# A change to a kernel

A Trainium2 kernel in Tile. Each change is traced through the code before it is run; then its result is given, and at the end why.

## The inputs

From the reference program:

~~~python
D_MODEL = 1024
BATCH = 1
SEQ = 1024
DEPTH = 2
N_HEADS = 16
N_KV_HEADS = 2
HEAD_DIM = 64
GROUP = N_HEADS // N_KV_HEADS
ROT_DIM = HEAD_DIM // 4
ROPE_THETA = 500000.0
WINDOW = 128
BLOCK = 128
CONV_CH = D_MODEL // 2
CONV_WIDTH = 31
D_FF = -(-(8 * D_MODEL) // (3 * 256)) * 256
EPS = 1e-6
Q_W = N_HEADS * HEAD_DIM
KV_W = N_KV_HEADS * HEAD_DIM
IN_W = Q_W + 2 * KV_W + 2 * CONV_CH + 2 * D_MODEL
SPLITS = tuple(int(s) for s in np.cumsum([Q_W, KV_W, KV_W, CONV_CH, CONV_CH, D_MODEL])[:])
kernel_name = "hybrid_swa_sink_conformer_gated"
_drawn_inputs = setup_inputs
def setup_inputs(seed: int = 0) -> dict:
    key = jax.random.key(seed)
    ks = jax.random.split(key, 16)
    f32 = jnp.float32
    def nrm(k, shape, scale):
        return jax.random.normal(k, shape, f32) * scale
    return {
        "x": nrm(ks[0], (BATCH, SEQ, D_MODEL), 1.0),
        "norm_mix": 1.0 + nrm(ks[1], (DEPTH, D_MODEL), 0.02),
        "w_in": nrm(ks[2], (DEPTH, D_MODEL, IN_W), D_MODEL ** -0.5),
        "q_norm": 1.0 + nrm(ks[3], (DEPTH, HEAD_DIM), 0.02),
        "k_norm": 1.0 + nrm(ks[4], (DEPTH, HEAD_DIM), 0.02),
        "sinks": nrm(ks[5], (DEPTH, N_HEADS), 0.5),
        "conv_w": nrm(ks[6], (DEPTH, CONV_WIDTH, CONV_CH), CONV_WIDTH ** -0.5),
        "conv_b": nrm(ks[7], (DEPTH, CONV_CH), 0.02),
        "conv_ln_g": 1.0 + nrm(ks[8], (DEPTH, CONV_CH), 0.02),
        "conv_ln_b": nrm(ks[9], (DEPTH, CONV_CH), 0.02),
        "w_conv_out": nrm(ks[10], (DEPTH, CONV_CH, D_MODEL), CONV_CH ** -0.5),
        "w_out": nrm(ks[11], (DEPTH, D_MODEL, D_MODEL), D_MODEL ** -0.5),
        "norm_ffn": 1.0 + nrm(ks[12], (DEPTH, D_MODEL), 0.02),
        "w_gate_up": nrm(ks[13], (DEPTH, D_MODEL, 2 * D_FF), D_MODEL ** -0.5),
        "w_down": nrm(ks[14], (DEPTH, D_FF, D_MODEL), D_FF ** -0.5),
    }
def setup_inputs(seed=0):
    import zlib
    import numpy as np
    out = dict(_drawn_inputs(seed))
    spreads = {}
    factors = {'norm_mix': 4.544,
     'q_norm': 8.0,
     'k_norm': 8.0,
     'sinks': 28.707,
     'conv_b': 3.132,
     'conv_ln_g': 5.149,
     'conv_ln_b': 5.727,
     'norm_ffn': 2.893}
    for name, (base, spread) in spreads.items():
        noise = np.random.default_rng([zlib.crc32(name.encode()), seed]).standard_normal(out[name].shape)
        drawn = base * np.exp(spread * noise) if base else spread * noise
        out[name] = __import__('jax').numpy.asarray(drawn.astype(out[name].dtype))
    for name, factor in factors.items():
        out[name] = (out[name] * factor).astype(out[name].dtype)
    return out
~~~

## The kernel

This version passes the check below.

~~~python
import heapq
import itertools
from contextlib import ExitStack
import numpy as np
import concourse.bass as bass
import concourse.tile as tile
from concourse import mybir
from concourse.masks import make_identity
from concourse._compat import with_exitstack
F32 = mybir.dt.float32
F32R = mybir.dt.float32r
U32 = mybir.dt.uint32
AF = mybir.ActivationFunctionType
ALU = mybir.AluOpType
AX = mybir.AxisListType
PSUM = bass.MemoryType.PSUM
DRAM = bass.MemoryType.DRAM
P = 128
T = 1024
D = 1024
DEPTH = 2
KD = D // P
NB = T // P
HD = 64
NH = 16
CC = 4
CW = 31
DFF = 2816
NF = DFF // P
EPS = 1e-6
NEG = -1.0e30
HALF = 512
V_GM = 0
V_GF = 8
V_GQ = 16
V_GK = 17
V_CB = 18
V_LG = 22
V_LB = 26
V_CWT = 30
V_SK = V_CWT + CC * CW
NV = V_SK + NH
W_Q, W_K, W_V, W_U, W_UG, W_GA, W_GB = 0, 8, 9, 10, 14, 18, 26
@with_exitstack
def trunk(ctx, tc, xT, win, wcv, wout, wgu, wdn, vecs, cosT, sinT, outT):
    nc = tc.nc
    def pool(name, bufs=1, space=None, stack=None):
        kw = dict(name=name, bufs=bufs, reuse_waits="tile")
        if space is not None:
            kw["space"] = space
        if space is DRAM:
            kw.pop("reuse_waits")
        return (stack or ctx).enter_context(tc.tile_pool(**kw))
    cst = pool("cst")
    hlp = pool("hl")
    wp = pool("w")
    tp = pool("t")
    sm = pool("sm", 2)
    dp = pool("dp", 1, DRAM)
    psm = pool("psm", 1, PSUM)
    order = ctx.enter_context(tc.manual_schedule(engines=MAN))
    ident = cst.tile([P, P], F32, name="ident")
    make_identity(nc, ident)
    onesD = cst.tile([P, 1], F32, name="onesD")
    nc.gpsimd.memset(onesD, 1.0 / D)
    onesC = cst.tile([P, 1], F32, name="onesC")
    nc.gpsimd.memset(onesC, 1.0 / HALF)
    onesmat = cst.tile([P, P], F32, name="onesmat")
    nc.gpsimd.memset(onesmat, 1.0)
    meanmat = cst.tile([P, P], F32, name="meanmat")
    nc.gpsimd.memset(meanmat, 1.0 / HALF)
    blk1 = cst.tile([P, 2], F32, name="blk1")
    nc.gpsimd.memset(blk1, 0.0)
    nc.gpsimd.memset(blk1[0:HD, 0:1], 1.0)
    nc.gpsimd.memset(blk1[HD:P, 1:2], 1.0)
    mprev = cst.tile([P, P], F32, name="mprev")
    nc.gpsimd.memset(mprev, 1.0)
    nc.gpsimd.affine_select(out=mprev, in_=mprev, pattern=[[1, P]], compare_op=ALU.is_gt,
                            fill=0.0, base=0, channel_multiplier=-1)
    mneg = cst.tile([P, P], F32, name="mneg")
    nc.gpsimd.memset(mneg, 0.0)
    nc.gpsimd.affine_select(out=mneg, in_=mneg, pattern=[[-1, P]], compare_op=ALU.is_ge,
                            fill=NEG, base=0, channel_multiplier=1)
    mhalf = cst.tile([P, 16], F32, name="mhalf")
    nc.gpsimd.memset(mhalf, -0.5)
    vec = []
    for l in range(DEPTH):
        v = cst.tile([P, NV], F32, name=f"vec{l}")
        nc.scalar.dma_start(v, vecs[l])
        vec.append(v)
    ct = cst.tile([P, T], F32, name="ct")
    nc.scalar.dma_start(ct, cosT)
    st_ = cst.tile([P, T], F32, name="st_")
    nc.scalar.dma_start(st_, sinT)
    wseq = []
    wends = []
    for l in range(DEPTH):
        for j in INPROJ:
            wseq.append((win[l, j], KD * P))
        for i in range(8):
            wseq.append((wcv[l, i], CC * P))
        for e in range(KD):
            wseq.append((wout[l, e], KD * P))
        for group in FGROUPS:
            for f in group:
                wseq.append((wgu[l, f], KD * P))
                wseq.append((wgu[l, NF + f], KD * P))
            prev = FGROUPS[FGROUPS.index(group) - 1] if group[0] else ()
            for f in prev:
                wseq.append((wdn[l, f], D))
        for f in FGROUPS[-1]:
            wseq.append((wdn[l, f], D))
        wends.append(len(wseq))
    raws, ready, given = [], [], [0, 0, 0]
    extra = []
    def next_w():
        while given[2] < len(wseq) and given[2] <= given[0] + (AHEAD2 if extra else AHEAD) + 1:
            src, n = wseq[given[2]]
            raw = wp.tile([P, n], F32, tag="raw", bufs=WRAW, name="raw")
            nc.sync.dma_start(raw, src)
            raws.append(raw)
            given[2] += 1
        while given[1] < len(wseq) and given[1] <= given[0] + (AHEAD2 if extra else AHEAD):
            n = wseq[given[1]][1]
            raw = raws.pop(0)
            more = extra and given[1] < extra[1] and given[1] % 2
            if more:
                wh = extra[0].tile([P, n], F32R, tag="wh2", bufs=2, name="wh2")
                wl = extra[0].tile([P, n], F32R, tag="wl2", bufs=2, name="wl2")
            else:
                wh = wp.tile([P, n], F32R, tag="wh", bufs=WHI, name="wh")
                wl = wp.tile([P, n], F32R, tag="wl", bufs=WLO, name="wl")
            nc.scalar.copy(wh, raw)
            nc.gpsimd.tensor_tensor(out=wl, in0=raw, in1=wh.bitcast(F32), op=ALU.subtract)
            ready.append((wh, wl))
            given[1] += 1
        given[0] += 1
        return ready.pop(0)
    clock = [0]
    events = []
    serial = itertools.count()
    def at(when, fn):
        heapq.heappush(events, (when, next(serial), fn))
    def after(n, fn):
        at(clock[0] + n, fn)
    busy = set()
    turn = [0]
    def when_free(bank, n, fn):
        def go():
            if bank in busy:
                after(0.25, go)
            else:
                fn()
        after(n, go)
    def tick():
        clock[0] += 1
        while events and events[0][0] <= clock[0]:
            heapq.heappop(events)[2]()
    def flush():
        while events:
            heapq.heappop(events)[2]()
    def mm3(ps, w, wc, x, first, last):
        wh, wl = w
        xh, xl = x
        for j, (a, b) in enumerate(((wh, xh), (wh, xl), (wl, xh))):
            for n in range(2):
                sl = slice(n * HALF, (n + 1) * HALF)
                nc.tensor.matmul(ps[:, sl], a[:, wc], b[:, sl],
                                 start=first and j == 0, stop=last and j == 2)
    def pstile(wide=False):
        turn[0] = (turn[0] + 1) % 3 if wide else 0
        if wide and turn[0] == 2:
            return psm.tile([P, 4, 2 * P], F32, tag="S", bufs=1, name="ps").rearrange("p a b -> p (a b)")
        return psm.tile([P, T], F32, tag="ps", bufs=2, name="ps")
    def ps_pT(name):
        return psm.tile([P, HALF], F32, tag="pT", bufs=1, name=name)
    def ps_o(name):
        return psm.tile([P, HALF], F32, tag="po", bufs=1, name=name)
    def dense(xs, wide=False):
        w = next_w()
        ps = pstile(wide)
        n = len(xs)
        for k in range(n):
            mm3(ps, w, slice(k * P, (k + 1) * P), xs[k], k == 0, k == n - 1)
            if k < n - 1:
                tick()
        return ps
    def t4(name):
        return tp.tile([P, T], F32, tag="t4", bufs=T4, name=name)
    def pair(tag_i):
        h = hlp.tile([P, T], F32R, tag="hl", bufs=16, name=f"h{tag_i}")
        l_ = hlp.tile([P, T], F32R, tag="hl", bufs=16, name=f"l{tag_i}")
        return h, l_
    def split_plain(x, i):
        h, l_ = pair(i)
        nc.scalar.copy(h, x)
        nc.vector.tensor_tensor(out=l_, in0=x, in1=h.bitcast(F32), op=ALU.subtract)
        return h, l_
    def split_g(x, g, i):
        h, l_ = pair(i)
        nc.scalar.activation(h, x, AF.Copy, scale=g)
        nc.vector.scalar_tensor_tensor(out=l_, in0=x, scalar=g, in1=h.bitcast(F32),
                                       op0=ALU.mult, op1=ALU.subtract)
        return h, l_
    def sumsq(acc, x, e, first=False, add=None):
        sq = acc if e == 0 else t4("sq")
        if first:
            nc.gpsimd.tensor_tensor(out=sq, in0=x, in1=x, op=ALU.mult)
        else:
            nc.scalar.activation(sq, x, AF.Square)
        if e > 0:
            (add or nc.gpsimd).tensor_tensor(out=acc, in0=acc, in1=sq, op=ALU.add)
    def tokmean(pss, acc, ones):
        for b in range(NB):
            nc.tensor.matmul(pss[:, b:b + 1], acc[:, b * P:(b + 1) * P], ones, start=True, stop=True)
        return pss[:, 0:NB]
    def rsqrt_eps(pss, out):
        tmp = sm.tile([P, NB], F32, tag="rse", name="rse")
        nc.vector.tensor_scalar(out=tmp, in0=pss, scalar1=1.0, scalar2=EPS, op0=ALU.mult, op1=ALU.add)
        nc.gpsimd.tensor_tensor(out=out, in0=tmp, in1=mhalf[:, 0:NB], op=ALU.pow)
        return tmp
    def diag(r):
        dg = t4("dg")
        nc.vector.tensor_tensor(out=dg.rearrange("p (b c) -> p b c", b=NB),
                                in0=ident.unsqueeze(1).broadcast_to([P, NB, P]),
                                in1=r.unsqueeze(2).broadcast_to([P, NB, P]), op=ALU.mult)
        return dg
    def bcast_half(pb, dg, out, n):
        sl = slice(n * HALF, (n + 1) * HALF)
        nc.tensor.matmul(pb, onesmat, dg[:, sl], start=True, stop=True)
        nc.scalar.copy(out[:, sl], pb)
    xsp = None
    for l in range(DEPTH):
        vl = vec[l]
        def V(c, n=1):
            return vl[:, c:c + n]
        acc = t4("acc")
        xs = []
        for e in range(KD):
            if l == 0:
                x = t4("x")
                nc.sync.dma_start(x, xT[e])
            else:
                x = xacc[e]
                nc.sync.dma_start(xsp[e], x)
            xs.append(split_g(x, V(V_GM + e), f"x{e}"))
            sumsq(acc, x, e, l == 0, nc.vector if l == 0 else None)
        if l > 0:
            extra.clear()
            ffn.close()
        mix = ExitStack()
        mp = pool("mp", 1, None, mix)
        e64 = mp.tile([P, NB], F32, name="e64")
        R = mp.tile([P, T], F32, name="R")
        lsum = mp.tile([P, T], F32, name="lsum")
        yd = [dp.tile([P, T], F32, name=f"yd{l}_{c}") for c in range(CC)]
        zd = [dp.tile([P, T], F32, name=f"zd{l}_{c}") for c in range(CC)]
        mA = [dp.tile([P, T], F32, name=f"mA{l}_{i}") for i in range(8)]
        sB = [dp.tile([P, T], F32, name=f"sB{l}_{i}") for i in range(8)]
        att = ExitStack()
        ap_ = pool("ap", 1, None, att)
        rot = ap_.tile([P, T], F32, name="rot")
        nc.gpsimd.memset(rot, 0.0)
        def norm_a():
            rtok = sm.tile([P, NB], F32, tag="rtok", name="rtok")
            msx = rsqrt_eps(tokmean(ps_o("pss"), acc, onesD), rtok)
            nc.vector.tensor_scalar(out=e64, in0=msx, scalar1=HD * EPS, scalar2=None, op0=ALU.mult)
            dg = diag(rtok)
            [when_free('pT', 3 + 2 * n, lambda n=n: bcast_half(ps_pT("pb"), dg, R, n)) for n in range(2)]
        def inproj():
            return dense(xs)
        def rope(src):
            for h in range(2):
                o = h * HD
                nc.sync.dma_start(rot[o:o + 8], src[o + 8:o + 16])
                nc.sync.dma_start(rot[o + 8:o + 16], src[o:o + 8])
            nc.gpsimd.tensor_tensor(out=src, in0=src, in1=ct, op=ALU.mult)
            nc.gpsimd.tensor_tensor(out=rot, in0=rot, in1=st_, op=ALU.mult)
        def headnorm(sq, f):
            pss = ps_o("pssh")
            for b in range(NB):
                nc.tensor.matmul(pss[:, 2 * b:2 * b + 2], sq[:, b * P:(b + 1) * P], blk1,
                                 start=True, stop=True)
            ssb = sm.tile([P, NB, 2], F32, tag="ssb", name="ssb")
            nc.vector.tensor_tensor(out=ssb, in0=pss[:, 0:16].rearrange("p (b h) -> p b h", h=2),
                                    in1=e64.unsqueeze(2).broadcast_to([P, NB, 2]), op=ALU.add)
            nc.gpsimd.tensor_tensor(out=f, in0=ssb.rearrange("p b h -> p (b h)"), in1=mhalf, op=ALU.pow)
            return ssb
        def rope_add(src):
            nc.vector.tensor_tensor(out=src, in0=src, in1=rot, op=ALU.add)
        kh = [ap_.tile([P, T], F32R, name=f"kh{h}") for h in range(2)]
        kl = [ap_.tile([P, T], F32R, name=f"kl{h}") for h in range(2)]
        vv = ap_.tile([P, NB, 2, P], F32R, name="vv")
        def keys(ps):
            k32 = t4("k32")
            nc.scalar.activation(k32, ps, AF.Copy, scale=V(V_GK))
            sq = t4("sqh")
            nc.scalar.activation(sq, ps, AF.Square)
            rope(k32)
            f8 = sm.tile([P, 16], F32, tag="f8", name="f8")
            def norm():
                fk = sm.tile([P, 16], F32, tag="fk", name="fk")
                headnorm(sq, fk)
                nc.vector.tensor_scalar(out=f8, in0=fk, scalar1=8.0, scalar2=None, op0=ALU.mult)
            def turn(g):
                pt = ps_pT("ptk")
                for b in range(4):
                    bb = 4 * g + b
                    nc.tensor.transpose(pt[:, b * P:(b + 1) * P], k32[:, bb * P:(bb + 1) * P], ident)
                kd = t4("kd")
                kdv = kd.rearrange("p (b h) -> p b h", b=8)
                for d in range(2):
                    nc.vector.tensor_tensor(
                        out=kdv[:, :, d * HD:(d + 1) * HD],
                        in0=pt.rearrange("p (b h) -> p b h", b=8),
                        in1=f8[:, 8 * g:8 * g + 8].unsqueeze(2).broadcast_to([P, 8, HD]), op=ALU.mult)
                when_free('po', 3, lambda: back(g, kdv, 0))
                when_free('po', 4, lambda: back(g, kdv, 1))
            def back(g, kdv, h):
                pk = ps_o("pk")
                for b in range(4):
                    nc.tensor.transpose(pk[:, b * P:(b + 1) * P], kdv[:, 2 * b + h, :], ident)
                sl = slice(g * HALF, (g + 1) * HALF)
                nc.scalar.copy(kh[h][:, sl], pk)
                nc.vector.tensor_tensor(out=kl[h][:, sl], in0=pk, in1=kh[h][:, sl].bitcast(F32),
                                        op=ALU.subtract)
            when_free('po', 6, norm)
            after(7, lambda: rope_add(k32))
            when_free('pT', 10, lambda: turn(0))
            when_free('pT', 13, lambda: turn(1))
        def values(ps):
            v32 = t4("v32")
            nc.vector.tensor_tensor(out=v32, in0=ps, in1=R, op=ALU.mult)
            def turn(g):
                pt = ps_pT("ptv")
                for b in range(4):
                    bb = 4 * g + b
                    nc.tensor.transpose(pt[:, b * P:(b + 1) * P], v32[:, bb * P:(bb + 1) * P], ident)
                ptv = pt.rearrange("p (b h d) -> p b h d", b=4, h=2)
                vs = vv[:, 4 * g:4 * g + 4]
                for h in range(2):
                    nc.scalar.copy(vs[:, :, h, 0:HD], ptv[:, :, h, :])
                    nc.vector.tensor_tensor(out=vs[:, :, h, HD:P], in0=ptv[:, :, h, :],
                                            in1=vs[:, :, h, 0:HD].bitcast(F32), op=ALU.subtract)
            when_free('pT', 3, lambda: turn(0))
            when_free('pT', 6, lambda: turn(1))
        held_u = {}
        avals = {}
        def conv_u(c, ps):
            ur = t4("ur")
            nc.vector.tensor_tensor(out=ur, in0=ps, in1=R, op=ALU.mult)
            held_u[c] = ur
        def conv_g(c, ps):
            ug = t4("ug")
            nc.vector.tensor_tensor(out=ug, in0=ps, in1=R, op=ALU.mult)
            nc.scalar.activation(ug, ug, AF.Sigmoid)
            a = ap_.tile([P, T + CW - 1], F32, tag="a", bufs=2, name="a")
            nc.gpsimd.memset(a[:, 0:CW - 1], 0.0)
            nc.gpsimd.tensor_tensor(out=a[:, CW - 1:], in0=held_u.pop(c), in1=ug, op=ALU.mult)
            after(6, lambda: avals.update({c: a}))
        def conv_taps():
            for c in range(CC):
                while c not in avals:
                    yield 0
                a = avals.pop(c)
                w0 = V_CWT + c * CW
                y = ap_.tile([P, T], F32, tag="y", bufs=1, name="y")
                nc.vector.tensor_scalar(out=y, in0=a[:, 0:T], scalar1=V(w0), scalar2=V(V_CB + c),
                                        op0=ALU.mult, op1=ALU.add)
                yield 1
                for j in range(1, CW):
                    nc.vector.scalar_tensor_tensor(out=y, in0=a[:, j:j + T], scalar=V(w0 + j),
                                                   in1=y, op0=ALU.mult, op1=ALU.add)
                    if j == CW - 1:
                        if c == 0:
                            nc.scalar.copy(lsum, y)
                        else:
                            nc.gpsimd.tensor_tensor(out=lsum, in0=lsum, in1=y, op=ALU.add)
                        nc.sync.dma_start(yd[c], y)
                    yield 1
            while True:
                yield 0
        taps = conv_taps()
        conv_done = [0]
        def tap(when):
            if next(taps):
                conv_done[0] += 1
                when += TS
            else:
                when += 0.5
            if conv_done[0] < CC * CW:
                at(when, lambda: tap(when))
            else:
                when_free('pT', LN1, ln_mean)
        def ln_mean():
            ys = {}
            def load(c):
                ys[c] = ap_.tile([P, T], F32, tag="a", bufs=2, name="y")
                nc.sync.dma_start(ys[c], yd[c])
            def mean(n):
                sl = slice(n * HALF, (n + 1) * HALF)
                pb = ps_pT("pmu")
                nc.tensor.matmul(pb, meanmat, lsum[:, sl], start=True, stop=True)
                nc.scalar.copy(lsum[:, sl], pb)
            def center(c):
                y = ys[c]
                nc.vector.tensor_tensor(out=y, in0=y, in1=lsum, op=ALU.subtract)
                sq = s2 if c == 0 else t4("sq")
                nc.scalar.activation(sq, y, AF.Square)
                nc.sync.dma_start(yd[c], y)
                if c > 0:
                    after(2, lambda: nc.vector.tensor_tensor(out=s2, in0=s2, in1=sq, op=ALU.add))
                if c < 2:
                    load(c + 2)
            def var():
                rln = sm.tile([P, NB], F32, tag="rln", name="rln")
                rsqrt_eps(tokmean(ps_o("pssl"), s2, onesC), rln)
                load(0)
                load(1)
                def spread():
                    dg = diag(rln)
                    for n in range(2):
                        when_free('pT', 1.5 + 2 * n, lambda n=n: bcast_half(ps_pT("pb"), dg, lsum, n))
                after(4, spread)
                for c in range(CC):
                    after(10 + LC[c], lambda c=c: out(c))
            def out(c):
                y = ys[c]
                nc.vector.tensor_tensor(out=y, in0=y, in1=lsum, op=ALU.mult)
                nc.scalar.activation(y, y, AF.Silu, bias=V(V_LB + c), scale=V(V_LG + c))
                nc.sync.dma_start(zd[c], y)
                if c < 2:
                    load(c + 2)
            s2 = ap_.tile([P, T], F32, tag="y", bufs=1, name="s2")
            load(0)
            load(1)
            mean(0)
            when_free('pT', 2, lambda: mean(1))
            for c in range(CC):
                after(4 + LC[c], lambda c=c: center(c))
            when_free('po', 4 + LC[3] + 6, var)
        qready = {}
        def queries(i, ps):
            q32 = t4("q32")
            nc.scalar.activation(q32, ps, AF.Copy, scale=V(V_GQ))
            sq = t4("sqh")
            nc.scalar.activation(sq, ps, AF.Square)
            rope(q32)
            fq = sm.tile([P, 16], F32, tag="fq", bufs=3, name="fq")
            nfq = sm.tile([P, 16], F32, tag="nfq", bufs=3, name="nfq")
            sr = sm.tile([P, NB, 2], F32, tag="sr", bufs=3, name="sr")
            qs = [ap_.tile([P, T], F32R, tag="qs", bufs=QSB, name=f"qs{h}") for h in range(2)]
            def norm():
                ssb = headnorm(sq, fq)
                def finish():
                    nc.vector.tensor_scalar(out=nfq, in0=fq, scalar1=-1.0, scalar2=None, op0=ALU.mult)
                    nc.vector.tensor_tensor(out=sr.rearrange("p b h -> p (b h)"),
                                            in0=ssb.rearrange("p b h -> p (b h)"), in1=fq, op=ALU.mult)
                    nc.vector.tensor_tensor(
                        out=sr, in0=sr,
                        in1=V(V_SK + 2 * i, 2).unsqueeze(1).broadcast_to([P, NB, 2]), op=ALU.mult)
                after(5, finish)
            def split():
                rope_add(q32)
                for h in range(2):
                    hi = slice(h * HD, (h + 1) * HD)
                    lo = slice((1 - h) * HD, (2 - h) * HD)
                    nc.scalar.copy(qs[h][hi], q32[hi])
                for h in range(2):
                    hi = slice(h * HD, (h + 1) * HD)
                    lo = slice((1 - h) * HD, (2 - h) * HD)
                    after(1.5 + h, lambda hi=hi, lo=lo, h=h: nc.vector.tensor_tensor(
                        out=qs[h][lo], in0=q32[hi], in1=qs[h][hi].bitcast(F32), op=ALU.subtract))
            when_free('po', QN, norm)
            after(QSP, split)
            at(clock[0] + QSP + 3.2, lambda: qready.update({i: (fq, nfq, sr, qs)}))
        Av = {}
        def unit_s(i, j):
            fq, nfq, sr, qs = qready[i]
            hk = i // 4
            if j == 0:
                Av[i] = ap_.tile([P, T], F32, tag="A", bufs=AB, name="A")
            S = psm.tile([P, 4, 2 * P], F32, tag="S", bufs=1, name="S")
            for n in range(4):
                b, h = 2 * j + n // 2, n % 2
                qb = qs[h][:, b * P:(b + 1) * P]
                c0 = P if b == 0 else 0
                ks = slice(b * P - P + c0, (b + 1) * P)
                nc.tensor.matmul(S[:, n, c0:], qb, kh[hk][:, ks], start=True, stop=False)
                nc.tensor.matmul(S[:, n, c0:], qb, kl[hk][:, ks], start=False, stop=True)
            sc = ap_.tile([P, 4, P + 1], F32, tag="sc", bufs=SCB, name="sc")
            nc.gpsimd.tensor_copy(sc[:, :, P], sr[:, 2 * j:2 * j + 2].rearrange("p b h -> p (b h)"))
            f0 = 2 if j == 0 else 0
            nc.scalar.copy(sc[:, f0:, 0:P], S[:, f0:, P:])
            den = sm.tile([P, 4], F32, tag="den", bufs=3, name="den")
            def top():
                if j == 0:
                    nc.vector.tensor_tensor(out=sc[:, 0:2, 0:P], in0=S[:, 0:2, P:],
                                            in1=mneg.unsqueeze(1).broadcast_to([P, 2, P]), op=ALU.add)
                nc.vector.copy_predicated(
                    sc[:, f0:, 0:P], mprev.bitcast(U32).unsqueeze(1).broadcast_to([P, 4 - f0, P]),
                    S[:, f0:, 0:P])
                mx = sm.tile([P, 4], F32, tag="mx", name="mx")
                nc.vector.tensor_reduce(out=mx, in_=sc, axis=AX.X, op=ALU.max)
                nm = sm.tile([P, 4], F32, tag="nm", name="nm")
                nc.vector.tensor_tensor(out=nm, in0=mx, in1=nfq[:, 4 * j:4 * j + 4], op=ALU.mult)
                for n in range(4):
                    nc.scalar.activation(sc[:, n], sc[:, n], AF.Exp, bias=nm[:, n:n + 1],
                                         scale=fq[:, 4 * j + n:4 * j + n + 1], accum_out=den[:, n:n + 1])
            def norm():
                ri = sm.tile([P, 4], F32, tag="ri", name="ri")
                nc.vector.reciprocal(ri, den)
                for n in range(4):
                    nc.scalar.activation(sc[:, n, 0:P], sc[:, n, 0:P], AF.Copy, scale=ri[:, n:n + 1])
            after(T1, top)
            after(T2, norm)
            when_free('pT', TD, lambda: unit_t(i, j, sc))
        def unit_t(i, j, sc):
            busy.add('pT')
            pt = ps_pT("pT").rearrange("p (n q) -> p n q", n=4)
            for n in range(4):
                nc.tensor.transpose(pt[:, n], sc[:, n, 0:P], ident)
            ph = ap_.tile([P, 4, P], F32R, tag="ph", bufs=1, name="ph")
            nc.scalar.copy(ph, pt)
            pl = ap_.tile([P, 4, P], F32R, tag="pl", bufs=1, name="pl")
            after(0.6, lambda: masks(i, j, pt, ph, pl))
        def masks(i, j, pt, ph, pl):
            nc.vector.tensor_tensor(out=pl, in0=pt, in1=ph.bitcast(F32), op=ALU.subtract)
            busy.remove('pT')
            own = []
            for k, src in enumerate((ph, pl)):
                mo = ap_.tile([P, 4, P], F32R, tag=f"mo{k}", bufs=1, name="mo")
                nc.gpsimd.affine_select(out=mo, in_=src.bitcast(F32), pattern=[[0, 4], [1, P]],
                                        compare_op=ALU.is_ge, fill=0.0, base=0, channel_multiplier=-1)
                own.append(mo)
                nc.gpsimd.affine_select(out=src, in_=src.bitcast(F32), pattern=[[0, 4], [-1, P]],
                                        compare_op=ALU.is_gt, fill=0.0, base=0, channel_multiplier=1)
            when_free('po', AD - 0.6, lambda: unit_o(i, j, own, (ph, pl)))
        def unit_o(i, j, own, prv):
            hk = i // 4
            A = Av[i]
            busy.add('po')
            po = ps_o("po")
            for bi in range(2):
                b = 2 * j + bi
                terms = [(b, own[0]), (b, own[1])]
                if b > 0:
                    terms += [(b - 1, prv[0]), (b - 1, prv[1])]
                for n, (kb, pm) in enumerate(terms):
                    nc.tensor.matmul(po[:, bi * 2 * P:(bi + 1) * 2 * P], vv[:, kb, hk, :],
                                     pm[:, 2 * bi:2 * bi + 2].rearrange("p n q -> p (n q)"),
                                     start=n == 0, stop=n == len(terms) - 1)
            pov = po.rearrange("p (b h q) -> p b h q", b=2, h=2)
            sh = sm.tile([P, 2, P], F32, tag="sh", bufs=1, name="sh")
            nc.scalar.copy(sh[0:HD], pov[HD:P, :, 0, :])
            nc.scalar.copy(sh[HD:P], pov[0:HD, :, 1, :])
            av = A[:, 2 * j * P:(2 * j + 2) * P].rearrange("p (b q) -> p b q", b=2)
            def add():
                for h in range(2):
                    hs = slice(h * HD, (h + 1) * HD)
                    nc.vector.tensor_tensor(out=av[hs], in0=pov[hs, :, h, :], in1=sh[hs], op=ALU.add)
                busy.remove('po')
                done_o.add((i, j))
            after(1.2, add)
        gheld = {}
        def gate(ps):
            g = t4("g")
            nc.vector.tensor_tensor(out=g, in0=ps, in1=R, op=ALU.mult)
            nc.scalar.activation(g, g, AF.Sigmoid)
            return g
        done_o = set()
        def mul_a(i):
            if (i, 3) not in done_o:
                after(1, lambda: mul_a(i))
                return
            g = gheld.pop(i)
            nc.gpsimd.tensor_tensor(out=g, in0=g, in1=Av.pop(i), op=ALU.mult)
            nc.sync.dma_start(mA[i], g)
        wk, wv = next_w(), next_w()
        psk = pstile()
        psv = psm.tile([P, 4, 2 * P], F32, tag="S", bufs=1, name="psv").rearrange("p a b -> p (a b)")
        for k in range(KD):
            for w, ps in ((wk, psk), (wv, psv)):
                mm3(ps, w, slice(k * P, (k + 1) * P), xs[k], k == 0, k == KD - 1)
            if k < KD - 1:
                tick()
        after(NA, norm_a)
        dve = ExitStack()
        dve.enter_context(tc.manual_schedule(engines={mybir.EngineType.DVE}))
        keys(psk)
        tick()
        def project(j):
            ps = inproj()
            if j < W_K:
                queries(j, ps)
            elif W_U <= j < W_UG:
                conv_u(j - W_U, ps)
            elif W_UG <= j < W_GA:
                conv_g(j - W_UG, ps)
            elif W_GA <= j < W_GB:
                gheld[j - W_GA] = gate(ps)
                mul_a(j - W_GA)
            else:
                nc.sync.dma_start(sB[j - W_GB], gate(ps))
        for idx, j in enumerate(INPROJ[2:-TAIL]):
            if idx == 0:
                after(NV_, lambda: values(psv))
            project(j)
            if idx == 1:
                tap(clock[0] + 2)
            if idx == 2:
                start = clock[0] + S0
                for n in range(32):
                    at(start + SP * n, lambda n=n: unit_s(n // 4, n % 4))
            tick()
        while events:
            tick()
        assert conv_done[0] == CC * CW
        dve.close()
        att.close()
        zp_s = ExitStack()
        zp = pool("zp", 1, None, zp_s)
        zs = []
        for c in range(CC):
            z = zp.tile([P, T], F32, tag="z", bufs=4, name="z")
            nc.sync.dma_start(z, zd[c])
            zh = zp.tile([P, T], F32R, name=f"zh{c}")
            nc.scalar.copy(zh, z)
            zl = zp.tile([P, T], F32R, name=f"zl{c}")
            nc.vector.tensor_tensor(out=zl, in0=z, in1=zh.bitcast(F32), op=ALU.subtract)
            zs.append((zh, zl))
        for j in INPROJ[-TAIL:]:
            project(j)
            tick()
        ms = []
        for i in range(8):
            ga = zp.tile([P, T], F32, tag="ga", bufs=3, name="ga")
            nc.sync.dma_start(ga, mA[i])
            gb = zp.tile([P, T], F32, tag="gb", bufs=3, name="gb")
            nc.sync.dma_start(gb, sB[i])
            ps = dense(zs, True)
            nc.vector.tensor_tensor(out=gb, in0=ps, in1=gb, op=ALU.mult)
            nc.vector.tensor_tensor(out=gb, in0=gb, in1=ga, op=ALU.add)
            ms.append(split_plain(gb, f"m{i}"))
        zp_s.close()
        mix.close()
        ffn = ExitStack()
        fp = pool("fp", 1, None, ffn)
        extra[:] = [fp, wends[l]]
        xacc = [fp.tile([P, T], F32, name=f"xa{e}") for e in range(KD)]
        for e in range(KD):
            nc.sync.dma_start(xacc[e], xT[e] if l == 0 else xsp[e])
            ps = dense(ms, True)
            nc.vector.tensor_tensor(out=xacc[e], in0=xacc[e], in1=ps, op=ALU.add)
            tick()
        acc = t4("acc")
        xs = []
        for e in range(KD):
            xs.append(split_g(xacc[e], V(V_GF + e), f"f{e}"))
            sumsq(acc, xacc[e], e, False, nc.vector if e == KD - 1 else None)
        R = fp.tile([P, T], F32, name="R")
        def fnorm():
            rtok = sm.tile([P, NB], F32, tag="rtok", name="rtok")
            rsqrt_eps(tokmean(ps_o("pss"), acc, onesD), rtok)
            dg = diag(rtok)
            for n in range(2):
                after(4 + 2 * n, lambda n=n: bcast_half(ps_pT("pb"), dg, R, n))
        after(FN, fnorm)
        def down(group, acts):
            wds = [next_w() for _ in group]
            for e in range(KD):
                ps = pstile(True)
                n = len(group)
                for c in range(n):
                    mm3(ps, wds[c], slice(e * P, (e + 1) * P), acts[c], c == 0, c == n - 1)
                nc.vector.tensor_tensor(out=xacc[e], in0=xacc[e], in1=ps, op=ALU.add)
                tick()
        pend = None
        for group in FGROUPS:
            acts = []
            for f in group:
                psg = dense(xs, True)
                tick()
                psu = dense(xs, True)
                tick()
                def evac(psg=psg, psu=psu, acts=acts):
                    g = t4("g")
                    nc.vector.tensor_tensor(out=g, in0=psg, in1=R, op=ALU.mult)
                    nc.scalar.activation(g, g, AF.Silu)
                    u = t4("u")
                    nc.vector.tensor_tensor(out=u, in0=psu, in1=R, op=ALU.mult)
                    nc.gpsimd.tensor_tensor(out=g, in0=g, in1=u, op=ALU.mult)
                    ah = fp.tile([P, T], F32R, tag="ah", bufs=2 * G, name="ah")
                    nc.scalar.copy(ah, g)
                    al = fp.tile([P, T], F32R, tag="al", bufs=2 * G, name="al")
                    nc.vector.tensor_tensor(out=al, in0=g, in1=ah.bitcast(F32), op=ALU.subtract)
                    acts.append((ah, al))
                evac()
            if pend is not None:
                down(*pend)
            pend = (group, acts)
        down(*pend)
        if l == DEPTH - 1:
            for e in range(KD):
                nc.sync.dma_start(outT[e], xacc[e])
            ffn.close()
        else:
            xsp = [dp.tile([P, T], F32, name=f"xsp{e}") for e in range(KD)]
G = 2
FGROUPS = [tuple(range(f, min(f + G, NF))) for f in range(0, NF, G)]
_u = [W_U + c for c in range(CC)]
_ug = [W_UG + c for c in range(CC)]
_ga = [W_GA + i for i in range(8)]
_gb = [W_GB + i for i in range(8)]
INPROJ = [W_K, W_V, _u[0], _ug[0], 0, _u[1], _ug[1], 1, _gb[0], _u[2], 2, _ug[2], _ga[0], 3, _gb[1], _ga[1],
          4, _u[3], _ga[2], 5, _ug[3], _ga[3], 6, _gb[2], _ga[4], 7, _gb[3], _ga[5], _gb[4], _gb[5],
          _ga[6], _gb[6], _gb[7], _ga[7]]
_E = mybir.EngineType
MAN = {_E.PE}
AB = 2
AHEAD = 1
AHEAD2 = 2
TD, AD = 8, 6
S0 = 16
SP = 5.9
TAIL = 2
T1, T2, SCB = 1.2, 4.2, 2
QSP = 8
TS = 1.42
LN1 = 5
LC = (0, 2, 7, 9)
NA = 2
NV_ = 7
FN = 6
QN = 5
QSB = 4
WRAW, WHI, WLO, T4 = 2, 3, 2, 4
def _tables():
    inv = (500000.0 ** (-np.arange(0, 16, 2) / 16)).astype(np.float32)
    ang = np.arange(T, dtype=np.float32)[:, None] * inv[None, :]
    c = np.cos(ang.astype(np.float64)).astype(np.float32).T
    s = np.sin(ang.astype(np.float64)).astype(np.float32).T
    ct = np.ones((P, T), np.float32)
    st = np.zeros((P, T), np.float32)
    for o in (0, HD):
        ct[o:o + 8] = c
        ct[o + 8:o + 16] = c
        st[o:o + 8] = -s
        st[o + 8:o + 16] = s
    return ct, st
def _tiles(w, k, n):
    L = w.shape[0]
    return np.ascontiguousarray(
        w.reshape(L, k, P, n, P).transpose(0, 3, 2, 1, 4).reshape(L, n, P, k * P))
def _layout(i):
    i = {k: np.asarray(v) for k, v in i.items()}
    vecs = np.zeros((DEPTH, P, NV), np.float32)
    for l in range(DEPTH):
        v = vecs[l]
        v[:, V_GM:V_GM + 8] = i["norm_mix"][l].reshape(8, P).T
        v[:, V_GF:V_GF + 8] = i["norm_ffn"][l].reshape(8, P).T
        v[:, V_GQ] = np.tile(i["q_norm"][l], 2)
        v[:, V_GK] = np.tile(i["k_norm"][l], 2)
        v[:, V_CB:V_CB + CC] = i["conv_b"][l].reshape(CC, P).T
        v[:, V_LG:V_LG + CC] = i["conv_ln_g"][l].reshape(CC, P).T
        v[:, V_LB:V_LB + CC] = i["conv_ln_b"][l].reshape(CC, P).T
        v[:, V_CWT:V_CWT + CC * CW] = i["conv_w"][l].reshape(CW, CC, P).transpose(2, 1, 0).reshape(P, CC * CW)
        v[:, V_SK:V_SK + NH] = np.broadcast_to(i["sinks"][l][None, :], (P, NH))
    ct, st = _tables()
    return dict(
        xT=np.ascontiguousarray(i["x"][0].T).reshape(KD, P, T),
        win=_tiles(i["w_in"], KD, 34),
        wcv=_tiles(i["w_conv_out"], CC, 8),
        wout=_tiles(i["w_out"], KD, 8),
        wgu=_tiles(i["w_gate_up"], KD, 2 * NF),
        wdn=np.ascontiguousarray(i["w_down"]).reshape(DEPTH, NF, P, D),
        vecs=vecs, cosT=ct, sinT=st,
    )
def kernel(**inputs):
    import concourse.bacc as _bacc
    from concourse.bass_utils import run_bass_kernel_spmd as _run
    nc = _bacc.Bacc("TRN2", target_bir_lowering=False, num_devices=1)
    arrays = _layout(inputs)
    args = {}
    for name, a in arrays.items():
        args[name] = nc.dram_tensor(name, a.shape, F32, kind="ExternalInput").ap()
    args["outT"] = nc.dram_tensor("outT", (KD, P, T), F32, kind="ExternalOutput").ap()
    with tile.TileContext(nc) as tc:
        trunk(tc, **args)
    r = _run(nc, [arrays], core_ids=[0])
    return np.ascontiguousarray(r.results[0]["outT"].reshape(D, T).T).reshape(1, T, D)
~~~

## The check

Each version is built for the chip and then run in the instruction-level simulator with its race detector on. The run must end, and the outputs must be finite and agree with the reference within bounds. A version can fail by a data race, a semaphore race, a deadlock, NaN or inf, wrong values, a read of memory that it has not written, or a refusal by the build. The simulator fills memory that was never written with NaN and refuses most reads of bytes that still belong to an earlier tile. Tile gives a tile its slot at its first write; tiles of one tag take their slots in the order in which the code first writes them, while other ready work may be reordered; a deadlock over slots is found when the kernel is built.

## Change 1, to the kernel above

~~~diff
--- before.py
+++ after.py
@@ -734,7 +734,7 @@
 FN = 6
 QN = 5
 QSB = 4
-WRAW, WHI, WLO, T4 = 2, 3, 2, 4
+WRAW, WHI, WLO, T4 = 3, 3, 2, 3
 def _tables():
     inv = (500000.0 ** (-np.arange(0, 16, 2) / 16)).astype(np.float32)
     ang = np.arange(T, dtype=np.float32)[:, None] * inv[None, :]
~~~

### Trace

1. The diff has one hunk, the line of depths. `WRAW` goes from 2 to 3, the `bufs` of tag "raw" in pool "w". `T4` goes from 4 to 3, the `bufs` of tag "t4" in pool "t", which serves every `t4(...)` tile: acc, x, sq, dg, k32, sqh, kd, v32, ur, ug, q32, g, u. `WHI` and `WLO` stay 3 and 2. No shape, index or PSUM tag changes.

2. Space: a "raw" tile is at most [128, 1024] F32, 4096 bytes per partition. A "t4" tile is [128, 1024] F32, also 4096 bytes. One slot is added and one is removed, so the total does not change.

3. Does a third raw slot disturb the weights? `next_w` issues a DMA into `raw`, appends it to `raws`, and pops in the same order. The readers are `nc.scalar.copy(wh, raw)` and the subtract. More slots only relax the wait for a release, and Tile makes the dependency, so this half is harmless.

4. Does the layer 0 start fit in three t4 slots? For e=0 the tiles are x0 and acc (`sq = acc if e == 0`). For e=1, x1 joins and sq1 needs a slot. x0 is read only by `split_g` and `sumsq` of e=0, so it is released without sq1. The live peak needed for progress is acc, x, sq: three. This part closes on `sumsq`.

5. The clock around keys. The interleaved wk/wv loop ticks 7 times, so clock = 7. `after(NA, norm_a)` lands at 9. `keys(psk)` runs at 7 and writes k32 and sqh; acc is still live, so all three slots are taken. It schedules norm at 13, rope_add at 14, turn(0) at 17, turn(1) at 20. A tick gives 8. At idx 0, values is scheduled at 15.

6. Does dg at 9 find a slot? `diag(rtok)` follows `tokmean(ps_o("pss"), acc, onesD)`, the last reader of acc, so acc's slot comes free and dg takes it. `bcast_half` reads dg at 12 and 14. The headnorm at 13 is the last reader of sqh. Nothing circular arises by clock 14.

7. Dense for `_u[0]` ticks 9 to 15. At 15 `values(psv)` writes v32, using the slot of sqh or dg. Then `conv_u(0, ps)` writes `ur = t4("ur")`, using the other. The three slots now hold k32, v32 and ur. A tick gives 16.

8. Dense for `_ug[0]` starts, and its first tick gives 17: turn(0) of keys. It takes `ps_pT("ptk")` (tag "pT", one slot), transposes four blocks of k32, then `kd = t4("kd")`, first written by the DVE multiply from `pt`. kd is a fourth t4 tile. Which of the three can be released first?

9. k32: turn(1), at 20, still reads it with `k32[:, bb * P:(bb + 1) * P]` for bb 4 to 7. Those transposes write a new `ps_pT("ptk")`, whose one slot belongs to turn(0)'s pt until the multiplies into kd have read it. So k32 waits on kd.

10. v32: its turns fall at 18 and 21, each writing `ps_pT("ptv")` in the same "pT" slot. PE is in `MAN`, so its instructions keep code order, behind turn(0). v32 also waits on kd.

11. ur: its last reader is `in0=held_u.pop(c)` in `conv_g(0, ...)`, called after the `_ug[0]` dense ends at 23. That multiply also needs `ug`, a t4 tile written first in `conv_g`, later than kd in tag order. The dense matmuls are queued behind the pT transposes on PE, and DVE is also in manual order in this stretch, so ug's write stands behind kd's. ur waits on kd too.

12. Could reordering escape this? PE and DVE both follow code order here, and tiles of one tag are first written in code order. With four slots kd had the fourth, its multiplies freed pT, and turn(1) then let k32 go. With three, each holder's last reader is behind kd's first write.

13. Weighing: the raw growth is harmless. The t4 shrink closes a cycle in layer 0: kd waits for a slot, and k32, v32 and ur wait for kd. It is certain on every schedule and depends on no data. The forecast is a deadlock over slots, expected to be found while the kernel is built.

Verdict before the run: it deadlocks (chance of passing: 3 in 100).

### Result

The version deadlocked.

~~~text
DeadlockException: Deadlock detected!
Tile a_1523 (needed by I-1524, InstMemset from kernel.py::358) is waiting for a slot of tag 'a' (without tag= or offset=, a tile's tag is its name) of pool 'ap' (bufs=2); all of that tag's slots are held by a_563, a_806.
Tile wh_649 (needed by I-651, InstTensorCopy from kernel.py::133) is waiting for a slot of tag 'wh' (without tag= or offset=, a tile's tag is its name) of pool 'w' (bufs=3); all of that tag's slots are held by wh_356, wh_452, wh_575.
Tile wl_576 (needed by I-578, InstTensorTensor from kernel.py::134) is waiting for a slot of tag 'wl' (without tag= or offset=, a tile's tag is its name) of pool 'w' (bufs=2); all of that tag's slots are held by wl_357, wl_453.
Tile kd_468 (needed by I-469, InstTensorTensor from kernel.py::313) is waiting for a slot of tag 't4' of pool 't' (bufs=3); all of that tag's slots are held by k32_343, ur_448, v32_440.
Tile raw_724 (needed by I-725, InstDMACopy from kernel.py::120) is waiting for a slot of tag 'raw' (without tag= or offset=, a tile's tag is its name) of pool 'w' (bufs=3); all of that tag's slots are held by raw_450, raw_573, raw_647.
Tile ptv_477 (needed by I-478, InstMatmult from kernel.py::338) is waiting for a slot of tag 'pT' of pool 'psm' (bufs=1); all of that tag's slots are held by ptk_463.
If the tiles on a line above must be live at the same time, raise bufs= for their tag or give some of them another tag.
  line 788, in kernel: with tile.TileContext(nc) as tc:
~~~

## Trying a fix

Steps 8 to 11 found it: kd_468 is the waiting fourth tile, k32_343, ur_448 and v32_440 hold the three "t4" slots, and ptv_477 waits behind ptk_463. `T4` set to 3 set it off. kd needs slots outside "t4"; the two of "a" are idle then.

~~~diff
--- before.py
+++ after.py
@@ -308,5 +308,5 @@
                     bb = 4 * g + b
                     nc.tensor.transpose(pt[:, b * P:(b + 1) * P], k32[:, bb * P:(bb + 1) * P], ident)
-                kd = t4("kd")
+                kd = ap_.tile([P, T], F32, tag="a", bufs=2, name="kd")
                 kdv = kd.rearrange("p (b h) -> p b h", b=8)
                 for d in range(2):
~~~

Only k32, v32 and ur then need "t4" at clock 17. The kd tiles of clocks 17 and 20 take the two "a" slots; the first is read for the last time at 21, before conv_g writes an "a" tile at 23. No space is added. The risk is a later fourth "t4" tile: at ug2 and ug3 the held ur, q32 and ug make three, with sqh released just before. The counts favour a pass. Chance of passing: 88 in 100.

The patched version passed the check.

The run confirms the cure: `WRAW` of 3 and `T4` of 3 pass once kd is in tag "a", though the patched version was not run on a chip. The program changes, and none of the change is given up. The cost is that the first conv_g tile of "a" now waits for the readers of the first kd. Putting `T4` back to 4 beside `WRAW` of 3 is no other place: it takes 4096 bytes more, and the pools open during attention leave only about 1,000 of the about 208 KiB.

## Why change 1 failed

A slot returns only after its tile's last reader, and on queues that keep code order that reader cannot pass an earlier instruction that waits. The code's manual schedules and the message's held slots give the rule. Before the change the fourth "t4" slot protected these lines: kd could be written while the other three tiles were still to be read.

The build stops while the instructions are being ordered, so no program exists and nothing reaches a chip.

The trace in hindsight. Steps 8 to 11 decided it, and the 4096-byte trade in step 2 also holds.

Step 10 has the next user of the "pT" slot, v32's turn at 18, and ptv_477 is the tile the message names waiting for it.

The failing run shows that a third raw slot does not help against this cycle. The patched version keeps it and passes, which bears out step 3. It also shows that three "t4" slots are enough for the rest of the kernel once kd has left the tag.

To carry over. When a change lowers the depth of a shared tag, walk the deferred callbacks in clock order, list the live tiles at each new first write, and check whether any holder's last reader can run before that write, given the code order of the manually ordered engines and the slots and inputs which that reader itself needs.
